# A change to a kernel

A Trainium2 kernel in raw Bass. Each change is traced through the code before it is run; then its result is given, and at the end why.

## The inputs

From the reference program:

~~~python
D_MODEL = 1024
BATCH = 1
SEQ = 1024
DEPTH = 2
DEC_BATCH = 8
DEC_SEQ = 4
PAST_LEN = 2048
PAGE_SIZE = 128
HEAD_DIM = 64
SSD_HEADS = 8
SSD_INNER = SSD_HEADS * HEAD_DIM
SSD_GROUPS = 2
SSD_STATE = 64
SSD_CONV_W = 4
SSD_CONV_DIM = SSD_INNER + 2 * SSD_GROUPS * SSD_STATE
SSD_CHUNK = 128
ATT_HEADS = 4
ATT_WIDTH = ATT_HEADS * HEAD_DIM
IDX_HEADS = 4
IDX_DIM = 64
TOPK_MAX = 256
Q_BLOCK = 128
ROPE_THETA = 10000.0
CC_GROUPS = 4
CC_WIDTH = CC_GROUPS * HEAD_DIM
CC_CONV_W = 31
MIX_WIDTH = SSD_INNER + ATT_WIDTH + CC_WIDTH
D_FF = 2816
FFN_CONV_W = 3
ALPHA = (2 * DEPTH) ** 0.25
BETA = (8 * DEPTH) ** -0.25
EPS = 1e-5
IN_SIZES = (SSD_INNER, SSD_CONV_DIM, SSD_HEADS,
            ATT_WIDTH, ATT_WIDTH, ATT_WIDTH,
            IDX_HEADS * IDX_DIM, IDX_DIM, IDX_HEADS,
            2 * CC_WIDTH)
D_IN = sum(IN_SIZES)
kernel_name = 'hybrid_ssd_dsa_conformer_decoder_step'
~~~

The reference program's inputs, by name, type and shape:

~~~text
x_prompt: float32 [1, 1024, 1024]
x_sample: float32 [8, 4, 1024]
cache_k: float32 [160, 2, 128, 4, 64]
cache_v: float32 [160, 2, 128, 4, 64]
cache_kidx: float32 [160, 2, 128, 64]
page_table: int32 [8, 16]
state_ssm: float32 [8, 2, 8, 64, 64]
state_ssd_conv: float32 [8, 2, 3, 768]
state_cc_conv: float32 [8, 2, 30, 256]
state_ffn_conv: float32 [8, 2, 2, 5632]
ln0_g: float32 [1024]
ln0_b: float32 [1024]
w_in: float32 [2, 1024, 2892]
ssd_conv_w: float32 [2, 4, 768]
ssd_conv_b: float32 [2, 768]
ssd_dt_bias: float32 [2, 8]
ssd_a_log: float32 [2, 8]
ssd_d: float32 [2, 8]
ssd_norm_g: float32 [2, 512]
cc_conv_w: float32 [2, 31, 256]
cc_conv_b: float32 [2, 256]
cc_ln_g: float32 [2, 256]
cc_ln_b: float32 [2, 256]
w_out: float32 [2, 1024, 1024]
ln1_g: float32 [2, 1024]
ln1_b: float32 [2, 1024]
ffn_w_up: float32 [2, 1024, 5632]
ffn_conv_w: float32 [2, 3, 5632]
ffn_conv_b: float32 [2, 5632]
ffn_w_down: float32 [2, 2816, 1024]
ln2_g: float32 [2, 1024]
ln2_b: float32 [2, 1024]
~~~

## The kernel

This version passes the check below. Parts that the changes do not touch are left out, as marked.

~~~python
from contextlib import ExitStack
import numpy as np
import concourse.bass as bass
from concourse import mybir
F32 = mybir.dt.float32
I32 = mybir.dt.int32
BF16 = mybir.dt.bfloat16
F16 = mybir.dt.float16
F32R = mybir.dt.float32r
ALU = mybir.AluOpType
ACT = mybir.ActivationFunctionType
AX = mybir.AxisListType
D_MODEL, SEQ, DEPTH, DEC_BATCH, DEC_SEQ, PAST_LEN, PAGE = 1024, 1024, 2, 8, 4, 2048, 128
# ... lines 14 to 23 left out
PAGES = PAST_LEN // PAGE
# ... lines 25 to 53 left out
for _n, _w in (("ident", P), ("causal", P), ("causalT", P), ("tri", P), ("rot", P), ("dup", P), ("rotdup", P), ("swap", P),
               ("causalT_s", NS), ("tri_s", NS), ("block_s", NS), ("newmask", NS), ("rep", P), ("quarter", P), ("qsel", 4), ("below", 7), ("surplus", 7), ("repT", NS),
               ("hsel", IDX_HEADS), ("bsel", DEC_BATCH), ("cos", TOK), ("sin", TOK)):
    CONSTS[_n] = (_c, _w)
# ... lines 58 to 60 left out
    h = width - 1
    return h, h + SEQ, h + DEC_SEQ, h + SEQ + DEC_BATCH * (h + DEC_SEQ)
SSD_H, SSD_S0, SSD_SEG, SSD_LEN = seg(SSD_W)
CC_H, CC_S0, CC_SEG, CC_LEN = seg(CC_W)
FFN_H, FFN_S0, FFN_SEG, FFN_LEN = seg(FFN_W)
SLOT = KT * P
NSLOT = 4
ROWS = DEC_BATCH * 16
JOBS = [("in", T_KI), ("in", T_QI), ("dup",), ("rotdup",), ("turn",), ("in", T_QI + 1), ("rot", T_QI), ("rot", T_QI + 1)]
N_IDX = len(JOBS)
IN_ORDER = [T_GATE, T_GLU, T_GATE + 1, T_GLU + 1] + list(range(T_XBC, T_GATE)) + list(range(T_Z, N_IN))
for _j in IN_ORDER:
    if _j == T_Q:
        JOBS.append(("mean", "cc"))
    if _j == T_Q + 1:
        JOBS.append(("var", "cc"))
    JOBS.append(("in", _j))
    if _j - 1 in (T_K, T_K + 1, T_Q, T_Q + 1):
        JOBS.append(("rot", _j - 1))
N_A = len(JOBS)
JOBS.append(("var", "rms"))
THIRDS, WHOLE = 3, 2
BY_THIRD = range(WHOLE, KT)
JOBS += [("out", _j) for _j in range(WHOLE)]
JOBS += [("third", _t, _j) for _t in range(THIRDS) for _j in BY_THIRD]
_up = 0
for _g in range(GROUPS):
    _end = min(2 * FG * (_g + 1) + 2, 2 * FF)
    JOBS += [("up", _i) for _i in range(_up, _end)] + [("down", _g, _j) for _j in range(KT)]
    _up = _end
JOB = {name: n for n, name in enumerate(JOBS)}
STREAM = DEC_BATCH * PAGES // 4
IDX_LOADS = STREAM // 4
KEPT_APART = (1, 2)
LOADS = [("in", _j) for _j in range(T_XBC)] + [("kidx", _g) for _g in range(IDX_LOADS) if _g not in KEPT_APART]
LOADS += [("in", _j) for _j in IN_ORDER]
QUADS = DEC_BATCH // 4
FRESH_TICKS = [2 * PAGES * (_quad + 1) + 2 for _quad in range(QUADS)]
LOADS += [(_k, _g) for _k in ("key", "value") for _g in range(STREAM)]
LOADS += [n for n in JOBS if n[0] in ("out", "up", "down")]
SLOTS, ARRIVED = {}, {}
# ... lines 102 to 108 stand in the diff
NORM_BASE = {"cc": 0, "rms": 2}
BLOCKS = [(i, h) for i in range(NCHUNK) for h in range(ATT_HEADS)]
TURNED_AT, WEIGHED_AT = 4, 7
def turns_of_pair(p):
    return range(max(3 * (p - TURNED_AT), 0), min(max(3 * (p - TURNED_AT) + 3, 0), 9))
def exps_of_pair(p):
    return range(max(4 * (p - TURNED_AT + 1), 0), min(max(4 * (p - TURNED_AT + 1) + 4, 0), 2 * QUARTERS + QUADS))
def values_of_pair(p):
    return range(max(3 * (p - WEIGHED_AT), 0), min(max(3 * (p - WEIGHED_AT) + 3, 0), STREAM))
SCORED = [(i, t, k, min(512, (i + 1) * P - k)) for i in range(2, NCHUNK) for t in range(2) for k in range(0, (i + 1) * P, 512)]
SCANNED = (3, 4, 5, 6, 7)
SCAN_SCALE = 2.0 ** 24
BITS_OF_JOB = {_j: 2 for _j in range(T_XBC, T_K + 1)}
BITS_OF_JOB[T_K + 1] = 1
LAST_BITS = T_K + 1
assert sum(BITS_OF_JOB.values()) == 31
CHUNKS = [(c * P, P) for c in range(NCHUNK)] + [(SEQ, NS)]
NORM_SKIP = {"cc": 0, "rms": 1}
NORM_ORDER = {"cc": 1, "rms": 2}
LN_FIRST = {"ln0": 0, "ln1": 0, "ln2": THIRDS}
IDX_SCALE, ATT_SCALE = HEAD ** -0.5, HEAD ** -0.5
WORK_SIZE = 25584
def build(nc, xT, w_in, w_out, w_up, w_down, vec, ln0, const, pages, cache_k, cache_v, cache_kidx,
          ssm_in, ssd_in, cc_in, ffn_in, yT, kT_out, v_out, ki_out, ssm_p, ssm_s, ssd_out, cc_out, ffn_out):
    ctx = ExitStack()
    with ctx:
        def sb(name, shape, dt=F32):
            return ctx.enter_context(nc.sbuf_tensor(name, shape, dt))
        def sem(name):
            return ctx.enter_context(nc.semaphore(name))
        def sb_twice(name, shape):
            with nc.sbuf_tensor(name, shape, F32) as plain:
                pass
            return plain, sb(name + "_parts", shape, F32R)
        X, X_PARTS = sb_twice("X", [P, KT, TOK])
        MIX, MIX_PARTS = sb_twice("MIX", [P, KT, TOK])
        VEC = sb("VEC", [P, NVEC])
        LN0 = sb("LN0", [P, 2 * KT])
        CONST = sb("CONST", [P, NCONST])
        PT = sb("PT", [1, DEC_BATCH * PAGES], I32)
        ONES = sb("ONES", [P, P])
# ... lines 150 to 152 left out
        RING, RING_PARTS = sb_twice("RING", [P, NSLOT, SLOT])
# ... lines 154 to 161 left out
        at = [0]
# ... lines 163 to 198 left out
        at[0] = xbc_at
# ... lines 200 to 202 left out
        at[0] = rest
        CC = view(2, CC_LEN)
        at[0] = qi_at
# ... lines 206 to 210 left out
        at[0] = rest
        RELU = view(SKEYS)
        at[0] = xbc_at
        half_stream = STREAM // 2
# ... lines 215 to 222 left out
        at[0] = VTOK_AT
        SCAN_ASIDE = [view((i + 1) * P // 2).bitcast(BF16) for i in SCANNED]
        assert at[0] <= VTOK_AT + (NCHUNK + 1) * 256
        at[0] = WORK_SIZE - 5 * len(SCANNED)
        SCAN_SUM, SCAN_LIMIT, SCAN_TRIED, SCAN_ONE, SCAN_NEXT = (view(len(SCANNED)) for _ in range(5))
        at[0] = qi_at
# ... lines 229 to 236 left out
        at[0] = rest
# ... lines 238 to 245 left out
        at[0] = xbc_at
# ... lines 247 to 253 left out
        at[0] = qi_at
# ... lines 255 to 257 left out
        at[0] = 0
# ... lines 259 to 266 left out
        HID = view(NHID, TOK)
        at[0] = hid_at
        HIDL = view(NHID, TOK, parts=True)
        at[0] = WORK_SIZE - 10 * THIRD
        ln_at = at[0]
        TOTAL, SQUARES, SUMSQ, RSTD = view(THIRDS, THIRD), view(2, THIRD), view(2, THIRD), view(THIRDS, THIRD)
        at[0] = ln_at + THIRDS * THIRD
        FOUR_SQUARES = view(4, THIRD)
        at[0] = u_at
        n_by_third = len(BY_THIRD)
        WOUT_HIGH = view(n_by_third, SLOT, parts=True)
        wout_at = at[0]
        WOUT = view(n_by_third, SLOT)
        at[0] = wout_at
        WOUT_LOW = view(n_by_third, SLOT, parts=True)
        assert at[0] <= ln_at
        def ring(name):
            return RING[:, SLOTS[name], :]
        def cache_page(name):
            return ring(name)[:, 0:1024].rearrange("p (j n) -> p j n", j=4)
        const_loaded, set_up, cleared, engines_done, acked = (sem(n) for n in (
            "const_loaded", "set_up", "cleared", "engines_done", "acked"))
        x_loaded, vector_first_step = [sem(f"x_loaded{t}") for t in range(THIRDS)], sem("vector_first_step")
        stage_done = sem("stage_done")
        full = [sem("bank_set_full0"), sem("bank_set_full1")]
        free = [sem("bank_set_free0"), sem("bank_set_free1")]
        loaded = [sem(f"slot_loaded{s}") for s in range(NSLOT)]
        vec_loaded, hist_loaded, stored = sem("vec_loaded"), sem("hist_loaded"), sem("stored")
        vector_step, scalar_step, pool_step = sem("vector_step"), sem("scalar_step"), sem("pool_step")
        hist_set, saved, conv_done, silu_done, cc_ready = (sem(n) for n in (
            "history_set", "states_saved", "conv_done", "silu_done", "cc_ready"))
        cc_convolved = sem("cc_convolved")
        ranked, scan_tried, scan_counted, scan_found, scan_next = (sem(n) for n in (
            "ranked", "scan_tried", "scan_counted", "scan_found", "scan_next"))
        soft_v, soft_a = sem("softplus_by_vector"), sem("softplus_by_scalar")
        ln_ready, ln_sq, ln_used, ln_std, ln_mul, ln_out = (sem(n) for n in (
            "norm_ready", "norm_squared", "norm_squares_used", "norm_rstd", "norm_scaled", "norm_out"))
        tot = {n: sem("third_" + n) for n in ("sum", "mean", "centred", "squared", "taken", "var", "rstd", "inverse",
                                              "scaled", "out")}
        idx_full, idx_relu, idx_added = sem("index_products"), sem("index_relu"), sem("index_added")
        tr_full, tr_used = sem("pages_turned"), sem("pages_used")
        tr_copied = [sem("even_pages_copied"), sem("odd_pages_copied")]
# ... lines 309 to 314 stand in the diff
                                            "weighed", "y", "h", "state", "masked", "first_group")}
        att = {n: sem("att_" + n) for n in ("scores", "inverted", "masked", "exp", "normed", "turned", "copied", "out",
                                            "out_read")}
        smp = {n: sem("sample_" + n) for n in ("swap", "q", "w", "wmat", "products", "relu", "scores", "kq", "repq",
                                               "chosen", "added", "max", "exp", "turned", "copied", "weighed", "outs",
                                               "out")}
        wout_loaded = [sem(f"w_out_loaded{j}") for j in BY_THIRD]
        first_low, wout_high, wout_low = sem("first_weights_low"), sem("w_out_high"), sem("w_out_low")
        w_high, w_low, in_high, in_low, hid_high, hid_low = (sem(n) for n in (
            "weights_high", "weights_low", "input_high", "input_low", "hidden_high", "hidden_low"))
        u_hist, u_conv, gate_done, hid_done, ffn_saved = (sem(n) for n in (
            "up_history", "up_convolved", "gate_done", "hidden_done", "ffn_state_saved"))
        layer_sems = range(stage_done.num, ffn_saved.num + 1)
        block = ctx.enter_context(nc.Block())
        def index_pages(g):
            return WHIGH_PLAIN[:, KEPT_APART.index(g), :] if g in KEPT_APART else ring(("kidx", g))
        def load_index_pages(eng, layer, g, first, n):
            dst = index_pages(g)
            done = kidx_apart[KEPT_APART.index(g)] if g in KEPT_APART else loaded[SLOTS[("kidx", g)]]
# ... lines 334 to 340 stand in the diff
            for j in pages_of_group:
# ... lines 342 to 348 stand in the diff
            def mark(self, ins):
                ins.then_inc(self.sem, 1)
                self.n += 1
                return self.n
            def wait(self, mark):
                self.eng.wait_ge(self.sem, mark)
            def then_wait(self, ins):
                ins.then_inc(self.sem, 1)
                self.n += 1
                self.eng.wait_ge(self.sem, self.n)
        class Stages:
            def __init__(self, eng):
                self.eng, self.n = eng, 0
            def end(self):
                self.n += 1
                self.eng.drain().then_inc(stage_done, 1)
                self.eng.wait_ge(stage_done, 4 * self.n)
        def between_layers(eng):
            eng.drain().then_inc(engines_done, 1)
            eng.wait_ge(cleared, 1)
            eng.drain().then_inc(acked, 1)
        def key_bank(k):
            return bank((6, 2)[k % 2])
        def bank(b, n=512, rows=slice(0, P)):
            return PS[rows, 512 * b:512 * b + n]
        def job_psum(n, w=TOK, rows=slice(0, P), first=0):
            b = 3 * (n % 2) * 512 + first
            return PS[rows, b:b + w]
        def thirds(n):
            b = 3 * (n % 2) * 512
            return PS[:, b:b + 3 * 512].rearrange("p (a b) -> p a b", a=3)[:, :, 0:THIRD]
        def in_thirds(a):
            return a.rearrange("p (a b) -> p a b", a=3)
        def split_width(name):
            return min(FG, FF - name[1] * FG) if name[0] == "down" else KT
        def low_part(eng, m, done):
            w = split_width(SPLIT[m]) * P
            eng.wait_ge(w_high, m + 1)
            raw = ring(SPLIT[m])[:, 0:w]
            low = RING_PARTS[:, SLOTS[SPLIT[m]], 0:w]
            eng.tensor_tensor(low, raw, WHIGH[:, m % 2, 0:w].bitcast(F32), ALU.subtract).then_inc(done, 1)
        def await_full(eng, n):
            eng.wait_ge(full[n % 2], n // 2 + 1)
        def await_freed(eng, n):
            eng.wait_ge(free[n % 2], n // 2 + 1)
# ... lines 394 to 416 left out
        def _(sp):
# ... lines 418 to 422 left out
            with sp.Fori(0, DEPTH) as layer:
# ... lines 424 to 431 left out
                sp.sem_clear(cleared)
                def store(dst, src):
                    sp.dma_start(dst, src).then_inc(stored, 16)
                sp.dma_start(VEC[:, :], vec[layer, :, :]).then_inc(vec_loaded, 16)
                sp.dma_start(SSDH[:, :, :], ssd_in[layer, :, :, :]).then_inc(hist_loaded, 16)
                sp.dma_start(CCH[:, :, :], cc_in[layer, :, :, :]).then_inc(hist_loaded, 16)
                for n, name in enumerate(LOADS):
                    kind, slot = name[0], n % NSLOT
                    if name == ("kidx", 6):
                        sp.wait_ge(stage_done, 4 * 1)
                        store(ki_out[layer, :, :], KID[0:HEAD, :])
                    elif name == ("key", NSLOT):
                        sp.wait_ge(saved, 8)
                        store(ssd_out[layer, :, :, :], SSDO[:, :, :])
                        store(cc_out[layer, :, :, :], CCO[:, :, :])
                        sp.wait_ge(stage_done, 4 * 3)
                        sp.dma_start(HS[:, :, :, :], ssm_in[layer, :, :, :, :]).then_inc(ssm_loaded, 16)
                        for t in range(2):
                            store(kT_out[layer, t, :, :], KTL[:, t, :])
                        store(v_out[layer, 0:P, 0:NCHUNK, :], VTOK[:, 0:NCHUNK, :])
                        store(v_out[layer, 0:NS, NCHUNK, :], VTOK[0:NS, NCHUNK, :])
                    elif name == ("value", NSLOT):
                        sp.wait_ge(ssd["state"], NCHUNK)
                        store(ssm_p[layer, :, :, :], HP[:, :, :])
                        sp.wait_ge(ssd["state"], NCHUNK + 1)
                        store(ssm_s[layer, :, :, :, :], HS[:, :, :, :])
                    if name == ("up", NSLOT - WHOLE):
                        sp.wait_ge(stage_done, 4 * 5)
                        for i, j in enumerate(BY_THIRD):
                            sp.dma_start(WOUT[:, i, :], w_out[layer, j, :, :]).then_inc(wout_loaded[i], 16)
                        sp.dma_start(FFO[:, :, FFN_H:], ffn_in[layer, :, :, :]).then_inc(hist_loaded, 16)
                    if n >= NSLOT:
                        old = LOADS[n - NSLOT]
                        if old[0] in ("in", "out", "up", "down"):
                            await_full(sp, JOB[old])
                        elif old[0] == "value":
                            sp.wait_ge(v_used, old[1] + 1)
                        elif old[0] == "key":
                            sp.wait_ge(k_used, old[1] + 1)
                        else:
                            sp.wait_ge(tr_full, 4 * old[1] + 4)
# ... lines 473 to 479 stand in the diff
                        sp.dma_start(RING[:, slot, 0:KT * P], w_out[layer, name[1], :, :]).then_inc(loaded[slot], 16)
                    elif kind == "up":
                        sp.dma_start(RING[:, slot, 0:KT * P], w_up[layer, name[1], :, :]).then_inc(loaded[slot], 16)
                    else:
                        first, w = name[1] * FG * P, split_width(name) * P
                        sp.dma_start(RING[:, slot, 0:w], w_down[layer, name[2], :, first:first + w]
                                     ).then_inc(loaded[slot], 16)
                sp.wait_ge(ffn_saved, 2 * FF)
                store(ffn_out[layer, :, :, :], FFO[:, :, :])
                for t in range(THIRDS - 1):
                    sp.wait_ge(tot["out"], KT * (LN_FIRST["ln2"] + t + 1))
                    store(third_of(yT, t), third_of(X[:, :, :], t))
                sp.wait_ge(stored, 16 * 12)
                sp.wait_ge(stage_done, 4 * 6)
            store(third_of(yT, THIRDS - 1), third_of(X[:, :, :], THIRDS - 1))
            sp.wait_ge(stored, 16 * 13)
        @block.gpsimd
        def _(pool):
            pool.memset(ONES[:, :], 1.0)
            for n, t in MEAN.items():
                pool.memset(t[:, :], 1.0 / n)
            pool.memset(EPSC[:, :], EPS)
            pool.drain().then_inc(set_up, 1)
            pool.wait_ge(const_loaded, 48)
            with pool.Fori(0, DEPTH) as layer:
                between_layers(pool)
                stage = Stages(pool)
                stage.end()
                pool.memset(QIS_WMAT, 0.0).then_inc(pool_step, 1)
                pool.wait_ge(stored, 16 * 1)
                stage.end()
                pool.wait_ge(hist_loaded, 32)
                for t in range(6):
                    pool.memset(XBC[:, t, 0:SSD_H], 0.0)
                    pool.tensor_copy(samples(XBC[:, t, SSD_S0:], SSD_SEG, 0, SSD_H), by_sample(SSDH[:, t, :], SSD_H))
                for t in range(2):
                    pool.memset(CC[:, t, 0:CC_H], 0.0)
                    pool.tensor_copy(samples(CC[:, t, CC_S0:], CC_SEG, 0, CC_H), by_sample(CCH[:, t, :], CC_H))
                pool.drain().then_inc(hist_set, 1)
                pool.memset(SCAN_ONE.bitcast(I32), 1)
                for t in range(2):
                    await_freed(pool, JOB[("in", T_GLU + t)])
                    pool.tensor_copy(CCO[:, t, 0:CC_H], CC[:, t, SEQ:SEQ + CC_H])
                    pool.tensor_copy(by_sample(CCO[:, t, CC_H:], CC_H),
                                     samples(CC[:, t, CC_S0:], CC_SEG, DEC_SEQ, CC_H)).then_inc(saved, 1)
                for t in range(6):
                    await_freed(pool, JOB[("in", T_XBC + t)])
                    pool.tensor_copy(SSDO[:, t, 0:SSD_H], XBC[:, t, SEQ:SEQ + SSD_H])
                    pool.tensor_copy(by_sample(SSDO[:, t, SSD_H:], SSD_H),
                                     samples(XBC[:, t, SSD_S0:], SSD_SEG, DEC_SEQ, SSD_H)).then_inc(saved, 1)
                pool.drain()
                pool.wait_ge(scan_found, 1)
                pool.tensor_tensor(SCAN_NEXT.bitcast(I32), FOUND.bitcast(I32)[:, SCANNED[0] - 2:SCANNED[-1] - 1],
                                   SCAN_ONE.bitcast(I32), ALU.add).then_inc(scan_next, 1)
                pool.wait_ge(stored, 16 * 3)
                stage.end()
                pool.memset(KQ[:, :, :, :], 0.0).then_inc(pool_step, 1)
                pool.tensor_copy(IDENT16, c("ident"))
# ... lines 538 to 543 stand in the diff
                    pool.wait_ge(att["inverted"], n + 1)
                    s = SC[n % 4][:, 0:(i + 1) * P]
                    pool.tensor_scalar(s, s, RSUM[:, n:n + 1], 1.0, ALU.mult, ALU.mult).then_inc(att["normed"], 1)
                stage.end()
                for m in range(WHOLE, WHOLE + 2):
                    low_part(pool, m, w_low)
                await_full(pool, JOB[("third", THIRDS - 1, KT - 1)])
                for b in range(2):
                    pool.memset(U[:, b, 0:FFN_H], 0.0)
                pool.wait_ge(hist_loaded, 48)
                def set_history(i):
                    if i >= 2:
                        pool.wait_ge(u_conv, i - 1)
                        pool.wait_ge(ffn_saved, i - 1)
                    pool.tensor_copy(samples(U[:, i % 2, FFN_S0:], FFN_SEG, 0, FFN_H),
                                     by_sample(FFO[:, i, FFN_H:], FFN_H)).then_inc(u_hist, 1)
                set_history(0)
                for m in range(WHOLE, len(SPLIT)):
                    name = SPLIT[m]
                    if name[0] == "up":
                        i = name[1]
                        if i + 1 < 2 * FF:
                            set_history(i + 1)
                        await_freed(pool, JOB[name])
                        pool.tensor_copy(FFO[:, i, 0:FFN_H], U[:, i % 2, SEQ:SEQ + FFN_H])
                        pool.tensor_copy(by_sample(FFO[:, i, FFN_H:], FFN_H),
                                         samples(U[:, i % 2, FFN_S0:], FFN_SEG, DEC_SEQ, FFN_H)).then_inc(ffn_saved, 1)
                    if m + 2 < len(SPLIT):
                        low_part(pool, m + 2, w_low)
                    if name[0] == "up" and i % 2:
                        t = i // 2
                        b = t % NHID
                        pool.wait_ge(hid_high, t + 1)
                        pool.tensor_tensor(HIDL[:, b, :], HID[:, b, :], HIDH[:, b, :].bitcast(F32), ALU.subtract).then_inc(hid_low, 1)
                pool.wait_ge(ffn_saved, 2 * FF)
                stage.end()
        @block.tensor
        def _(pe):
            def product(n, stationary, moving, k_tiles):
                if n >= 2:
                    await_freed(pe, n - 2)
                for first, w in COLS:
# ... lines 586 to 589 left out
            def split_product(m, moving, await_moving=None):
# ... lines 591 to 594 left out
                for k in range(tiles):
                    if await_moving is not None:
                        await_moving(k)
                    w = slice(k * P, (k + 1) * P)
                    wh, wl = WHIGH[:, m % 2, w], RING_PARTS[:, SLOTS[name], w]
# ... lines 600 to 605 left out
            def split_third(n, dst, wh, wl, moving, t, await_moving=None):
                await_freed(pe, n - 2)
                for k in range(KT):
                    if await_moving is not None:
# ... lines 610 to 635 left out
            def weights(name):
                pe.wait_ge(loaded[SLOTS[name]], ARRIVED[name])
# ... lines 638 to 659 left out
            with pe.Fori(0, DEPTH) as layer:
                between_layers(pe)
                stage = Stages(pe)
                def project(n):
# ... lines 664 to 667 left out
                    elif name[0] == "in":
# ... lines 669 to 676 left out
                    elif name == ("mean", "cc"):
                        norm_mean("cc")
                    elif name == ("var", "cc"):
                        norm_var("cc")
                    elif name[0] in ("dup", "rotdup"):
                        await_freed(pe, JOB[("in", T_KI)])
                        product(n, lambda k: c(name[0], HEAD), lambda k: T0[0:HEAD, :], 1)
                    elif name[0] == "turn":
# ... lines 685 to 704 left out
                def turn_index(g):
                    whole, quarter = divmod(g, 4)
                    if quarter == 0:
                        if whole in KEPT_APART:
                            pe.wait_ge(kidx_apart[KEPT_APART.index(whole)], 256)
                        else:
                            pe.wait_ge(loaded[SLOTS[("kidx", whole)]], ARRIVED[("kidx", whole)])
# ... lines 712 to 718 left out
                for n, (i, t, k, w) in enumerate(SCORED):
                    if n >= 2:
                        pe.wait_ge(idx_relu, n - 1)
                    for odd in range(2):
                        r = slice(HEAD * odd, HEAD * odd + HEAD)
                        mm = pe.matmul(bank(2 * (n % 2) + odd, w), QI[r, t, i * P:(i + 1) * P], KID[r, k:k + w],
                                       start=True, stop=True)
                    mm.then_inc(idx_full, 1)
                    turn_index(n)
                pe.wait_ge(smp["q"], 1)
                pe.wait_ge(idx_relu, len(SCORED))
                turned = len(SCORED)
                for g in range(STREAM):
                    while turned < STREAM and (turned - len(SCORED)) * STREAM <= g * (STREAM - len(SCORED)):
                        turn_index(turned)
                        turned += 1
                    b, q = divmod(g, PAGES // 4)
                    pe.wait_ge(tr_copied[g % 2], g // 2 + 1)
                    for odd in range(2):
                        r = slice(HEAD * odd, HEAD * odd + HEAD)
                        mm = pe.matmul(bank(q // 2 * 2 + odd)[:, (q % 2) * 256:(q % 2) * 256 + 256],
                                       QIS[r, b * P:(b + 1) * P], KXT[g // half_stream][r, g % half_stream, :],
                                       start=b == 0 and q % 2 == 0, stop=b == DEC_BATCH - 1, skip_group_check=True)
                    mm.then_inc(tr_used, 1)
                for b in range(DEC_BATCH):
                    mm = pe.matmul(bank(4, NS), QIS[0:HEAD, b * P:(b + 1) * P], KID[0:HEAD, SEQ:TOK],
                                   start=b == 0, stop=b == DEC_BATCH - 1)
                mm.then_inc(smp["products"], 1)
                pe.wait_ge(smp["relu"], 1)
                pe.wait_ge(smp["wmat"], 1)
                for q in range(QUARTERS):
                    pe.matmul(bank(0, QKEYS), WMAT[:, q, :], RELU[:, q * QKEYS:(q + 1) * QKEYS],
                              start=q == 0, stop=q == QUARTERS - 1)
                mm = pe.matmul(bank(1, NS), WMAT[:, QUARTERS - 1, :], RELU[:, PAST_LEN:], start=True, stop=True)
                mm.then_inc(smp["scores"], 1)
                stage.end()
                for n in range(N_IDX, N_A):
                    project(n)
                stage.end()
                def turn_keys(k):
                    g, half = divmod(k, 2)
# ... lines 760 to 765 stand in the diff
                        pe.wait_ge(ssd["decay"], k // 8 + 1)
                    for j in (2 * half, 2 * half + 1):
                        for t in range(2):
                            mm = pe.transpose(key_bank(k)[:, (j % 2 * 2 + t) * P:(j % 2 * 2 + t + 1) * P],
                                              cache_page(name)[:, j, t * P:(t + 1) * P], c("ident"))
                    mm.then_inc(k_turned, 1)
                def score_keys(g):
                    quad, page = divmod(g, PAGES)
                    pe.wait_ge(k_copied, 2 * g + 2)
                    if g and page % 4 == 0:
                        pe.wait_ge(k_kept, 5 * quad + page // 4)
                    for t in range(2):
                        for j in range(4):
                            mm = pe.matmul(bank(7, 512, slice(32 * j, 32 * j + 32))[:, page % 4 * P:(page % 4 + 1) * P],
                                           KQ[:, 4 * quad + j, t, :], cache_page(("key", g))[:, j, t * P:(t + 1) * P],
                                           start=page % 4 == 0 and t == 0, stop=t == 1, skip_group_check=True)
                    mm.then_inc(k_used, 1)
                def score_fresh(quad):
                    pe.wait_ge(k_kept, 5 * quad + 4)
                    for t in range(2):
                        for j in range(4):
                            mm = pe.matmul(bank(7, NS, slice(32 * j, 32 * j + 32)), KQ[:, 4 * quad + j, t, :],
                                           KTL[:, t, SEQ:TOK], start=t == 0, stop=t == 1, skip_group_check=True)
                    mm.then_inc(k_fresh, 1)
                def key_tick(k):
                    if k < 2 * STREAM:
                        turn_keys(k)
                    if k % 2 and 1 <= k // 2 <= STREAM:
                        score_keys(k // 2 - 1)
                    if k in FRESH_TICKS:
                        score_fresh(FRESH_TICKS.index(k))
                def key_ticks(ch):
                    for k in range(8 * ch, min(8 * ch + 8, FRESH_TICKS[-1] + 1)):
                        key_tick(k)
                pe.wait_ge(ssd["da"], 1)
                pe.wait_ge(smp["kq"], 1)
                da = DA[:, 0:NCHUNK, :].rearrange("p c h -> p (c h)")
                pe.matmul(bank(1, 64), c("tri"), da, start=True, stop=True)
                pe.matmul(bank(1)[:, 64:128], ONES[:, :], da, start=True, stop=True)
                pe.matmul(bank(1, 512, slice(0, NS))[:, 128:136], c("tri_s", NS), DA[0:NS, NCHUNK, :], start=True, stop=True)
                pe.matmul(bank(1, 512, slice(0, NS))[:, 136:144], c("block_s", NS), DA[0:NS, NCHUNK, :], start=True, stop=True
                          ).then_inc(ssd["cum"], 1)
                def open_chunk(ch):
                    first, L = CHUNKS[ch]
                    cols, rows, last = slice(first, first + L), slice(0, L), ch == NCHUNK
                    if ch:
                        pe.wait_ge(k_copied, min(8 * ch, 2 * STREAM))
# ... lines 813 to 959 left out
                def weigh_values(g):
                    quad, page = divmod(g, PAGES)
                    name = ("value", g)
                    pe.wait_ge(loaded[SLOTS[name]], ARRIVED[name])
# ... lines 964 to 1014 left out
                def up_third(u, t):
                    name, n = ("up", u), JOB[("up", u)]
                    pe.wait_ge(w_low, u + 1)
                    mm = split_third(n, thirds(n)[:, t, :], WHIGH[:, (WHOLE + u) % 2, :], RING_PARTS[:, SLOTS[name], :], normed, t,
# ... lines 1019 to 1043 left out
        def _(act):
            def copy(dst, src):
                return act.activation(dst, src, ACT.Copy)
            def high_part(m):
# ... lines 1048 to 1050 left out
                act.wait_ge(loaded[SLOTS[name]], ARRIVED[name])
# ... lines 1052 to 1065 left out
            def ln_squares(name, t, ks):
                q = LN_FIRST[name] + t
                for k in ks:
                    act.wait_ge(tot["centred"], KT * q + k + 1)
                    if name == "ln1":
                        used = {0: 7 * q - 1, 1: 7 * q, 2: 7 * q + 1}.get(k, 7 * q + max(k - 2, 1))
# ... lines 1072 to 1084 left out
            def ln_out_parts(name, t, ks, gcol, bcol, params, high=None):
                q = LN_FIRST[name] + t
                for k in ks:
                    act.wait_ge(tot["scaled"], KT * q + k + 1)
                    src, bias, scale = ln_src(name, k, t), params[:, bcol + k:bcol + k + 1], params[:, gcol + k:gcol + k + 1]
                    if high is not None:
# ... lines 1091 to 1100 left out
            def norm(name, func, gcol, bcol, dst, params=VEC):
# ... lines 1102 to 1109 left out
                for k in range(tiles):
                    act.wait_ge(ln_mul, base + k + 1)
                    bias = 0.0 if bcol is None else params[:, bcol + k:bcol + k + 1]
# ... lines 1113 to 1117 left out
            with act.Fori(0, DEPTH) as layer:
# ... lines 1119 to 1130 left out
                def project(n):
# ... lines 1132 to 1140 left out
                    elif name == ("var", "cc"):
# ... lines 1142 to 1151 left out
                    elif j in (T_GATE, T_GATE + 1):
                        act.wait_ge(hist_set, 1)
                        act.activation(MIX[:, 6 + j - T_GATE, :], job_psum(n), ACT.Sigmoid).then_inc(f, 1)
                    elif T_Z <= j < T_K:
# ... lines 1156 to 1170 left out
                for n in range(N_IDX):
                    if n in (0, 2):
                        load_index_pages(act, layer, KEPT_APART[n // 2], 0, 16)
# ... lines 1174 to 1182 left out
                    act.activation(RELU[:, (n % 2) * SEQ:(n % 2) * SEQ + 2 * 512].rearrange("p (o k) -> p o k", o=2)[:, :, 0:w],
                                   bank(2 * (n % 2), 2 * 512).rearrange("p (o k) -> p o k", o=2)[:, :, 0:w],
                                   ACT.Relu, scale=IDX_SCALE).then_inc(idx_relu, 1)
                    if n % 2:
                        copy_turned_index(n)
                for g in range(len(SCORED) + 1, STREAM, 2):
                    copy_turned_index(g)
                act.wait_ge(smp["products"], 1)
                act.wait_ge(idx_added, len(SCORED))
                for half in range(2):
                    act.activation(
                        RELU[:, half * SEQ:(half + 1) * SEQ].rearrange("p (a o t) -> p a o t", o=2, t=P),
                        bank(2 * half, SEQ).rearrange("p (o a t) -> p a o t", o=2, t=P), ACT.Relu, scale=IDX_SCALE)
                act.activation(RELU[:, PAST_LEN:], bank(4, NS), ACT.Relu, scale=IDX_SCALE).then_inc(smp["relu"], 1)
                stage.end()
                scanned_bits = 0
                for n in range(N_IDX, N_A):
                    project(n)
                    for _ in range(BITS_OF_JOB.get(JOBS[n][-1], 0) if JOBS[n][0] == "in" else 0):
                        if scanned_bits == 0:
                            act.wait_ge(ranked, 1)
                        scanned_bits += 1
                        act.wait_ge(scan_tried, scanned_bits)
                        for s, i in enumerate(SCANNED):
                            w = (i + 1) * P
                            ins = act.activation(SCAN_ASIDE[s][:, 0:w], SEL[:, SEL_AT[i]:SEL_AT[i] + w], ACT.Sign,
                                                 bias=SCAN_TRIED[:, s:s + 1], scale=SCAN_SCALE,
                                                 accum_out=SCAN_SUM[:, s:s + 1])
                        ins.then_inc(scan_counted, 1)
                stage.end()
                def copy_keys(k):
                    g, half = divmod(k, 2)
                    act.wait_ge(k_turned, k + 1)
                    copy(ring(("key", g))[:, half * 512:(half + 1) * 512], key_bank(k)).then_inc(k_copied, 1)
                def key_tick(k):
                    if k < 2 * STREAM:
                        copy_keys(k)
                    g = k // 2 - 1
                    if k % 2 and g >= 0 and (g + 1) % 4 == 0 and g < STREAM:
                        quad, q = divmod(g // 4, QUARTERS)
                        act.wait_ge(k_used, g + 1)
                        copy(PAST[quad][:, q * QKEYS:(q + 1) * QKEYS], bank(7)).then_inc(k_kept, 1)
# ... lines 1225 to 1234 stand in the diff
                for ch, (first, L) in enumerate(CHUNKS):
                    rows = slice(0, L)
                    act.wait_ge(ssd["sums"], ch + 1)
                    if ch:
                        act.wait_ge(ssd["y"], ch)
                        act.wait_ge(ssd["state"], ch)
                    for h in range(SSD_HEADS):
                        act.activation(DEC[rows, h, 0:L], bank(2 + h // 4, 512, rows)[:, (h % 4) * P:(h % 4) * P + L],
                                       ACT.Exp, bias=NCUM[rows, ch, h:h + 1])
                    act.activation(E2[:, :, 0:L], bank(4).rearrange("p (j t) -> p j t", t=P)[:, :, 0:L],
                                   ACT.Exp).then_inc(ssd["decay"], 1)
                    for k in range(8 * ch, min(8 * ch + 8, FRESH_TICKS[-1] + 1)):
                        key_tick(k)
                norm("rms", ACT.Copy, V_RMSG, None, MIX[:, 0:4, :])
                stage.end()
                def exp(n):
                    i, h = BLOCKS[n]
                    keys = (i + 1) * P
                    act.wait_ge(att["masked"], n + 1)
                    act.activation(SC[n % 4][:, 0:keys], SC[n % 4][:, 0:keys], ACT.Exp, bias=NMAX[:, n:n + 1], scale=-1.0,
                                   accum_out=RSUM[:, n:n + 1]).then_inc(att["exp"], 1)
                def copy_turned(n):
                    i, h = BLOCKS[n]
                    keys = (i + 1) * P
                    act.wait_ge(att["turned"], n + 1)
                    if n >= 4:
                        act.wait_ge(att["out"], n // 2 - 1)
                    copy(PROBT[:, h, 0:keys], bank(4, keys)).then_inc(att["copied"], 1)
                def exp_sample(m):
                    if m == 0:
                        act.wait_ge(smp["max"], 1)
                    if m < 2 * QUARTERS:
                        quad, q = divmod(m, QUARTERS)
                        part, total = PAST[quad][:, q * QKEYS:(q + 1) * QKEYS], SSUMS[:, quad, q:q + 1]
                    else:
                        quad = m - 2 * QUARTERS
                        part, total = FRESH[:, quad, :], SSUMS[:, quad, QUARTERS:]
                    act.activation(part, part, ACT.Exp, bias=SMAX[:, quad:quad + 1], accum_out=total).then_inc(smp["exp"], 1)
                def copy_sample(m):
                    act.wait_ge(smp["turned"], m + 1)
                    if m == 0:
                        act.wait_ge(stored, 16 * 9)
# ... lines 1277 to 1284 left out
                for g in range(NSLOT):
                    load_pages(act, layer, ("value", g), (3,))
                for p in range(len(BLOCKS) // 2 + 1):
# ... lines 1288 to 1297 left out
                    for g in values_of_pair(p):
                        if g + NSLOT < STREAM:
                            act.wait_ge(v_used, g + 1)
                            load_pages(act, layer, ("value", g + NSLOT), (3,))
# ... lines 1302 to 1349 left out
        def _(dve):
# ... lines 1351 to 1402 left out
            with dve.Fori(0, DEPTH) as layer:
# ... lines 1404 to 1407 left out
                def convolve_by_taps(acc, src, taps, col, done):
# ... lines 1409 to 1416 left out
                    ins.then_inc(done, 1)
# ... lines 1418 to 1428 left out
                def spend(us, steps):
                    while us > 0 and steps:
                        spent = next(steps[0], None)
                        if spent is None:
# ... lines 1433 to 1440 left out
                def project(n):
                    name = JOBS[n]
                    if name == ("mean", "cc"):
                        while aside and aside[0] is not chosen:
                            spend(1, aside)
                        norm_centre("cc")
                    elif name == ("var", "cc"):
                        norm("cc")
                    elif name == ("in", T_KI):
# ... lines 1450 to 1464 left out
                    elif name[0] == "dup":
                        await_full(dve, n)
                        dve.tensor_tensor(KID, job_psum(n), c("cos"), ALU.mult).then_inc(free[n % 2], 1)
                    elif name[0] == "rotdup":
# ... lines 1469 to 1473 left out
                    elif name[0] == "turn":
# ... lines 1475 to 1482 left out
                    elif name[0] == "rot":
# ... lines 1484 to 1488 left out
                    elif T_XBC <= name[1] < T_GATE:
# ... lines 1490 to 1495 left out
                    elif T_GLU <= name[1] < T_Z:
# ... lines 1497 to 1507 left out
                    elif name[1] >= T_V:
# ... lines 1509 to 1560 left out
                for g in range(len(SCORED), STREAM, 2):
# ... lines 1562 to 1566 left out
                def choose():
# ... lines 1568 to 1583 left out
                    def count_all(op, limits, sets=sets):
                        def limit(j):
                            return 0.0 if limits is None else limits[:, j:j + 1]
# ... lines 1587 to 1669 left out
                def search(j):
                    for _ in range(BITS_OF_JOB.get(j, 0)):
# ... lines 1672 to 1831 left out
                dve.wait_ge(v_used, STREAM)
# ... lines 1833 to 1916 left out
                for m in range(WHOLE, len(SPLIT)):
# ... lines 1918 to 1938 left out
                    else:
# ... lines 1940 to 1948 left out
                        if g == GROUPS - 1:
# ... lines 1950 to 1953 left out
                            elif j:
# ... lines 1955 to 1962 left out
        at, w = CONSTS[name]
# ... lines 1964 to 2012 left out
def kernel(**inputs):
# ... lines 2014 to 2024 left out
    for l in range(DEPTH):
# ... lines 2026 to 2028 left out
        def per_tile(name, perm=None):
            x = _channels(a[name][l])
            x = x if perm is None else x[..., perm]
# ... lines 2032 to 2043 left out
    def state(name, perm=None):
        s = _channels(a[name])
        s = s if perm is None else s[..., perm]
# ... lines 2047 to 2066 left out
    args = [nc.dram_tensor(n, x.shape, mybir.dt.from_np(x.dtype), kind="ExternalInput").ap() for n, x in arrays.items()]
    args += [nc.dram_tensor(n, s, F32, kind="ExternalOutput").ap() for n, s in outs.items()]
# ... lines 2069 to 2081 left out
    def conv_of(x, h, perm=None):
        x = x.reshape(DEPTH, P, x.shape[2], 1 + DEC_BATCH, h)
        if perm is not None:
# ... lines 2085 to 2095 left out
~~~

## The check

Each version is built for the chip and then run in the instruction-level simulator with its race detector on. The run must end, and the outputs must be finite and agree with the reference within bounds. A version can fail by a data race, a semaphore race, a deadlock, NaN or inf, wrong values, a read of memory that it has not written, or a refusal by the build. The simulator fills memory that was never written with NaN and refuses most reads of bytes that still belong to an earlier tile. The race detector takes semaphore waits and drains, with what follows from them, as order. Queue order serves between TensorE's matmuls and transposes, except in the row-tile case below; on another engine it does not order a compute instruction's write after an earlier compute instruction's read, whatever the distance. It also counts as data races, when nothing orders them, two engines on one PSUM bank and 32-partition quadrant, reads included; two matmuls from different row tiles of one tiling mode into one bank and quadrant; and two Pool instructions in which different Q7 cores both read or both write the same 16 partitions, the cores being counted from each operand's start partition. A wait on an engine's compute instruction covers its earlier compute instructions. Most reads of SBUF or PSUM bytes last written under another tensor's name are refused, padding included.

## Change 1, to the kernel above

~~~diff
--- before.py
+++ after.py
@@ -102,7 +102,7 @@
 _sum = [0] * NSLOT
 for _n, _name in enumerate(LOADS):
     SLOTS[_name] = _n % NSLOT
-    _sum[_n % NSLOT] += {"kidx": 256, "key": 64, "value": 64}.get(_name[0], 16)
+    _sum[_n % NSLOT] += {"kidx": 256, "key": 64 if _name[1] < NSLOT else 32, "value": 64}.get(_name[0], 16)
     ARRIVED[_name] = _sum[_n % NSLOT]
 SPLIT = [n for n in JOBS if n[0] in ("out", "up", "down")]
 NORM_TILES = {"cc": 2, "rms": 4}
@@ -309,6 +309,7 @@
         kidx_apart = [sem("index_pages_loaded1"), sem("index_pages_loaded2")]
         v_used = sem("values_used")
         ssm_loaded = sem("ssm_loaded")
+        key_pages_by_pool = [sem(f"key_pages_by_pool{s}") for s in range(NSLOT)]
         k_turned, k_copied, k_used, k_fresh, k_kept = (sem(n) for n in (
             "keys_turned", "keys_copied", "keys_used", "fresh_keys_scored", "key_scores_kept"))
         ssd = {n: sem("ssd_" + n) for n in ("da", "cum", "seg", "ws", "turned", "taken", "scores", "sums", "decay",
@@ -334,7 +335,7 @@
             for j in range(first, first + n):
                 page = eng.value_load(PT[0:1, 16 * g + j:16 * g + j + 1], min_val=0, max_val=cache_k.shape[0] - 1)
                 eng.dma_start(dst[:, j * HEAD:(j + 1) * HEAD], cache_kidx[page, layer, :, :]).then_inc(done, 16)
-        def load_pages(eng, layer, name, pages_of_group):
+        def load_pages(eng, layer, name, pages_of_group, done=None):
             kind, g = name
             cache = {"key": cache_k, "value": cache_v}[kind]
             w = 256
@@ -342,7 +343,7 @@
                 at_page = (4 * (g // PAGES) + j) * PAGES + g % PAGES
                 page = eng.value_load(PT[0:1, at_page:at_page + 1], min_val=0, max_val=cache_k.shape[0] - 1)
                 eng.dma_start(RING[:, SLOTS[name], j * w:(j + 1) * w], cache[page, layer, :, :]
-                              ).then_inc(loaded[SLOTS[name]], 16)
+                              ).then_inc(loaded[SLOTS[name]] if done is None else done, 16)
         class Steps:
             def __init__(self, eng, s):
                 self.eng, self.sem, self.n = eng, s, 0
@@ -473,7 +474,7 @@
                     if kind == "kidx":
                         load_index_pages(sp, layer, name[1], 0, 16)
                     elif kind in ("key", "value"):
-                        load_pages(sp, layer, name, (0, 1, 2, 3) if kind == "key" and name[1] < NSLOT else (0, 1, 2))
+                        load_pages(sp, layer, name, (0, 1, 2, 3) if kind == "key" and name[1] < NSLOT else (0, 1) if kind == "key" else (0, 1, 2))
                     elif kind == "in":
                         sp.dma_start(RING[:, slot, 0:KT * P], w_in[layer, name[1], :, :]).then_inc(loaded[slot], 16)
                     elif kind == "out":
@@ -538,6 +539,9 @@
                 pool.tensor_copy(CAUSAL16, c("causalT"))
                 pool.tensor_copy(CAUSAL16_S[0:NS, :], c("causalT_s", NS))
                 pool.memset(HP[:, :, :], 0.0).then_inc(pool_step, 1)
+                for g in range(NSLOT, STREAM):
+                    pool.wait_ge(k_used, g - NSLOT + 1)
+                    load_pages(pool, layer, ("key", g), (2, 3), key_pages_by_pool[SLOTS[("key", g)]])
                 stage.end()
                 pool.memset(REPQ[:, :, :], 0.0).then_inc(pool_step, 1)
                 for n, (i, h) in enumerate(BLOCKS):
@@ -760,6 +764,8 @@
                     name = ("key", g)
                     if half == 0:
                         pe.wait_ge(loaded[SLOTS[name]], ARRIVED[name])
+                    elif g >= NSLOT:
+                        pe.wait_ge(key_pages_by_pool[SLOTS[name]], 32 * (g // NSLOT))
                     if k >= 2:
                         pe.wait_ge(k_copied, k - 1)
                     if k % 8 == 1:
@@ -1225,10 +1231,6 @@
                     if k in FRESH_TICKS:
                         act.wait_ge(k_fresh, FRESH_TICKS.index(k) + 1)
                         copy(FRESH[:, FRESH_TICKS.index(k), :], bank(7, NS)).then_inc(k_kept, 1)
-                    ahead = k // 2 + 2
-                    if k % 2 and NSLOT <= ahead < STREAM:
-                        act.wait_ge(k_used, ahead - NSLOT + 1)
-                        load_pages(act, layer, ("key", ahead), (3,))
                 act.wait_ge(ssd["seg"], 1)
                 act.activation(WS[:, 0:NCHUNK, :], WS[:, 0:NCHUNK, :], ACT.Exp)
                 act.activation(WS[0:NS, NCHUNK, :], WS[0:NS, NCHUNK, :], ACT.Exp).then_inc(ssd["ws"], 1)
~~~

### Trace

**Step 1. The hunks, in order.**
- `_sum`: key groups 4 and up add 32 instead of 64. This alters every `ARRIVED` value from key 4 on.
- `key_pages_by_pool`: four new semaphores, one per ring slot.
- `load_pages` signature: gains `done=None`.
- `load_pages` increment: goes to `loaded[slot]` or to `done`.
- SP: for keys with g >= 4 it loads pages 0 and 1. Keys 0..3 still take four pages and values three.
- Pool, after the `HP` memset: for g = 4..31 it waits on `k_used` and loads pages 2 and 3 into `RING`.
- PE `turn_keys`: the second half of g >= 4 waits for 32*(g//4) on the new semaphore.
- ACT `key_tick`: the load of page 3 and its `k_used` wait are removed.

**Step 2. The counts on `loaded`.** `STREAM` = 8*16//4 = 32. Every entry of `LOADS` has an integer at index 1: `("in", j)`, `("kidx", g)`, `("down", g, j)`. The dict expression therefore evaluates for all of them, though it matters only for keys. Keys 0..3 get four SP pages of 16, which is 64, as counted. Keys 4..31 get two SP pages, which is 32, as counted. ACT no longer adds 16 for them, and Pool increments another semaphore. Values keep three SP pages and one ACT page, 64 in all. Later `out`, `up` and `down` values shift by the same amounts. `ARRIVED` therefore equals the real totals.

**Step 3. The counts on the new semaphore.** Groups g and g+4 share a slot, since keys are consecutive in `LOADS` and the slot is n % 4. Slot of key 0: groups 4, 8, ..., 28 add 32 each. PE waits for 32 at g=4, 64 at g=8 and 224 at g=28. At g=31, 31//4 = 7 also gives 224, after seven groups. Could an increment of the following group fill a wait early? The DMAs of key 8 are issued after `k_used` >= 5. PE raises that in `score_keys(4)`, after `turn_keys(9)` has waited for 32. The wait for 32 can then be met only by the full count of both DMAs of key 4. This respects the Trainium skill's DMA page, where only the full 16 per transfer means that the data has landed.

**Step 4. Is the reset between layers complete?** `layer_sems = range(stage_done.num, ffn_saved.num + 1)`, and the new semaphores are created after `ssm_loaded` and before `ffn_saved`. They fall in the range if numbers follow creation, which the existing range already assumes for every name between. All 224 counts per slot are waited for by PE before its stage end, so no Pool increment is still outstanding at the clear. In layer 2 the waits start again from zero. The list names about 130 semaphores of the 256 on the core, of which some are reserved.

**Step 5. Can Pool overwrite pages in use?** Pool writes columns 512..1023 of the slot after `k_used >= g - 3`. For g=4 that is `k_used` >= 1, raised by the last matmul of `score_keys(0)`. That matmul reads `cache_page(("key", 0))`, which ACT's `copy_keys` had overwritten with turned keys. `score_keys` waits `k_copied >= 2*g + 2`, so both ACT writes are finished and the PE reads are covered. For g=17 the wait is 14, from group 13 in the same slot; for g=31 it is 28, from group 27. SP writes columns 0..511 at the same time, so the two writers are disjoint.

**Step 6. Are the pages there when read?** `turn_keys(2g)` has half 0 and reads j = 0, 1, columns 0..511, after `loaded`. `turn_keys(2g+1)` reads j = 2, 3, columns 512..1023, after the new wait. ACT's copy of half 0 writes `[0:512]` only, so it cannot meet the Pool DMA in flight. Its copy of half 1 waits `k_turned >= k + 1`, which follows PE's wait on Pool's pages. For groups 0..3 the `elif` is skipped and `ARRIVED` covers all four pages. The bytes are written and read under the name `RING`.

**Step 7. Who overwrites keys 28..31?** Value 0 reuses the slot of key 28. SP waits for `k_used` 29, which comes after PE's wait for 224 on that slot. ACT's page 3 of values 0..3 is issued after the stage end that follows. Both orders run through PE and cover Pool's DMA writes.

**Step 8. What went with the removed ACT block?** It held `act.wait_ge(k_used, ahead - NSLOT + 1)`. At k=5 it waited for `k_used` >= 1, at k=31 for 14. Did a later ACT access lean on it? `copy_keys` reads the key bank and writes the ring after its own `k_turned`. `PAST` and `FRESH` are written after `k_used >= g + 1` and `k_fresh`. The `DEC` and `E2` writes have `ssd` waits. For group g's ring write, earlier readers of the slot are ordered by `k_used` -> DMA -> PE wait -> `k_turned`. Each access keeps its own chain.

**Step 9. Can the new waits cycle?** PE at tick 2g+1 needs Pool's pages of g, which need `k_used` g-3. Before that turn PE has scored through group g-2, which makes `k_used` g-1. For g=4 it holds 3 and Pool needs 1; for g=31 it holds 30 and Pool needs 28. SP has the same margin for half 0. Pool reaches the loop after this stage's last `pool_step` increments, so PE's `smp["kq"]` and the `HP` users do not need anything behind the loop. `REPQ` is cleared after the stage end, as before. SP's waits at key 4 (`saved` 8 and `stage_done` 12) come from work before this stage. SP's wait for `ssd["state"]` at value 4 lies after all key loads. No cycle appears; PE lines 813 to 959 are left out.

**Step 10. Is Pool allowed these loads, and is `PT` ready?** A plain DRAM to SBUF copy is legal from the GpSimd queue. Each moves 128 rows of 256 elements with the dtypes that SP's queue already uses, so no cast arises. Pool waits `const_loaded` 48 once, before the loop. The lines that load `PT` are left out, so whether those 48 include it is not printed; 48 matches three DMAs, as for `CONST`, `LN0` and `PT`. `PT` was in any case read by SP and ACT for index pages before stage 1 to 3 ended, and Pool's loads come after three stage barriers, so the table has landed by then. At most four groups, eight Pool DMAs, are outstanding, a modest load on the descriptor rings.

**Step 11. Weighing.** No fault was found. The riskiest new access is Pool's write of pages 2 and 3 beside ACT's in-place copies and PE's transposes. `pool.wait_ge(k_used, g - NSLOT + 1)` closes the write side, and the `elif g >= NSLOT` wait closes the read side. The remaining doubt lies in the left-out setup lines. The forecast is that the version will pass.

Verdict before the run: it passes the check (chance of passing: 91 in 100).

### Result

The version failed with a semaphore race.

~~~text
SemaphoreRace: Pool (I-6188) drains, which waits for semaphore $165 key_pages_by_pool1 to reach 448, the software DGE's count for the DMAs it queued on it, but the semaphore is at 224 after being decremented or cleared without a dma_reset: on hardware Pool is still waiting (dma_reset the semaphore before clearing it).
~~~

## Trying a fix

The message names a Pool drain, I-6188, and `key_pages_by_pool1`. Loads issued by `load_pages(pool, ...)` use the software DGE, which keeps its own count per semaphore. Slot 1 takes groups 4, 8, ..., 28: seven groups of two pages, 7 * 32 = 224 per layer. `layer_sems` includes the four new semaphores and is cleared between layers, so after the second layer's loads the semaphore holds 224 while the DGE count stands at 2 * 224 = 448. The drain, likely the one in the `stage.end()` behind the new loop, then waits forever. Step 4 checked only the clear and the waits. The repair must reset the DGE counts of all four slots before that clear. Pool's last stage end suits: every load has landed, and the drain in `between_layers` precedes the clear.

~~~diff
--- before.py
+++ after.py
@@ -582,4 +582,5 @@
                 pool.wait_ge(ffn_saved, 2 * FF)
                 stage.end()
+                pool.dma_reset(range(key_pages_by_pool[0].num, key_pages_by_pool[-1].num + 1))
         @block.tensor
         def _(pe):
~~~

The reset puts the software DGE's four counts back to zero before the semaphores are cleared, so each layer's drain asks for 224 again, and PE's waits of 32 to 224 stay right. The reset follows all loads and PE's waits, and `engines_done` orders it before the clear. The main risk is the call's argument form, a range of numbers as in `layer_sems`; a second is the drain between reset and clear. Chance of passing: 77 in 100.

The patched version passed the check.

The passing run confirms that one `dma_reset` over the four semaphores is accepted and enough; it was not run on a chip. That slot 1 takes groups 4, 8, ..., 28 assumes that key 0 lies in slot 1, which depends on tile counts in left-out lines; every slot takes seven of groups 4 to 31, so 224 and 448 hold in any case. The patch cures the fault and gives up no part of the change. The line that clears `layer_sems` is left out, so its place after the reset was inferred. By the printed order, the reset could also stand directly after the `stage.end()` behind the load loop; that was not run.

## Why change 1 failed

The deciding rule comes from the message: a semaphore that counts software-DGE DMAs needs a `dma_reset` before its clear. Before the change the printed lines issued page loads from SP and ACT only, so clearing `loaded` left no such count behind. Why Pool's drains between that clear and the new loads raised no error is not explained by anything printed. By the message, a chip would be harmed: Pool would still be waiting in its drain (not run).

The trace in hindsight. Step 4 went wrong. It asked "Is the reset between layers complete?" and closed with "no Pool increment is still outstanding at the clear. In layer 2 the waits start again from zero." Both sentences hold for PE's waits, but the step assumed that the semaphore is the only counter, and that a clear safe for SP- and ACT-issued DMAs is safe for Pool's.

The printed code gave the cue. The change makes Pool issue DMAs inside `pool.Fori(0, DEPTH)`, on semaphores inside `layer_sems`, with `self.eng.drain()` directly after them.

Step 10 asked whether Pool may issue these loads, but tested only dtype, `PT` and ring load. It never visited the drain as a consumer of the software DGE's count, or the clear as something that leaves that count behind. Step 11's "No fault was found" falls with these. The per-layer sums, slot reuse and wait margins of steps 2, 3, 5 and 9 hold, and the patched version keeps them all.

To carry over. When DMAs move to the Pool queue, check whether their completion semaphore is later cleared or decremented, as between the trips of a device loop, without a `dma_reset` first. Compare the software DGE's running total with the value after the clear at each later Pool drain.
